# A change to a kernel

A Trainium2 kernel in raw Bass. Each change is traced through the code before it is run; then its result is given, and at the end why.

## The inputs

From the reference program:

~~~python
D_MODEL = 1024
BATCH = 1
SEQ = 1024
DEPTH = 1
DEC_BATCH = 8
DEC_SEQ = 8
PAST_LEN = 1024
PAGE_SIZE = 128
D_RNN = D_MODEL
N_RNN_BLOCKS = 8
RNN_BLOCK = D_RNN // N_RNN_BLOCKS
CONV_W = 4
RG_C = 8.0
N_HEADS = 8
HEAD_DIM = 64
KV_DIM = 2 * HEAD_DIM
D_ATTN = N_HEADS * KV_DIM
D_FF = 3 * D_MODEL
FFN_CONV_W = 3
N_BUCKETS = 32
MAX_DISTANCE = 128
Q_BLOCK = 128
EPS = 1e-6
D_IN = D_RNN + 3 * D_ATTN + 2 * D_MODEL
kernel_name = 'hawk_diffattn_gated_merge_convffn_step'
~~~

The reference program's inputs, by name, type and shape:

~~~text
x_prompt: float32 [1, 1024, 1024]
x_sample: float32 [8, 8, 1024]
cache_k: float32 [1, 80, 128, 8, 128]
cache_v: float32 [1, 80, 128, 8, 128]
page_table: int32 [8, 8]
state_rglru_h: float32 [1, 8, 1024]
state_rglru_conv: float32 [1, 8, 3, 1024]
state_ffn_conv: float32 [1, 8, 2, 6144]
w_in: float32 [1, 1024, 6144]
conv_w: float32 [1, 4, 1024]
conv_b: float32 [1, 1024]
rg_w_a: float32 [1, 8, 128, 128]
rg_b_a: float32 [1, 1024]
rg_w_x: float32 [1, 8, 128, 128]
rg_b_x: float32 [1, 1024]
rg_a_param: float32 [1, 1024]
lambda_q1: float32 [1, 64]
lambda_k1: float32 [1, 64]
lambda_q2: float32 [1, 64]
lambda_k2: float32 [1, 64]
subln_g: float32 [1, 128]
rel_bias: float32 [32, 8]
w_out: float32 [1, 1024, 1024]
norm_attn: float32 [1, 1024]
norm_ffn: float32 [1, 1024]
w_up: float32 [1, 1024, 6144]
ffn_conv_w: float32 [1, 3, 6144]
ffn_conv_b: float32 [1, 6144]
w_down: float32 [1, 3072, 1024]
norm_final: float32 [1024]
~~~

## The kernel

This version passes the check below. Parts that the changes do not touch are left out, as marked.

~~~python
import math
from contextlib import ExitStack, contextmanager
import numpy as np
import concourse.bass as bass
from concourse import mybir
F32 = mybir.dt.float32
F32R = mybir.dt.float32r
I32 = mybir.dt.int32
ALU = mybir.AluOpType
ACT = mybir.ActivationFunctionType
D = 1024
SEQ = 1024
# ... lines 13 to 20 left out
DFF = 3 * D
# ... lines 22 to 63 left out
def norm_tiles(nc, sb, sem, name, load, gain, dst_hi, dst_lo, ident, ps, NT=9):
# ... lines 65 to 154 left out
def setup(nc, sb, sem, ins, c):
# ... lines 156 to 195 left out
    with nc.Block() as block:
# ... lines 197 to 263 left out
        def _(dve):
# ... lines 265 to 277 left out
            dve.tensor_scalar(ltmp[:, 1:2], ltmp[:, 0:1], -LAMBDA_INIT, None, ALU.add).then_inc(s_nl, 1)
# ... lines 279 to 294 left out
            dve.tensor_scalar(sp_t[:, 2, :], sp_t[:, 1, :], 1.0, None, ALU.add).then_inc(s_w, 1)
            dve.wait_ge(s_ln, 1)
            link(dve.tensor_scalar(sp_t[:, 4, :], sp_t[:, 2, :], -1.0, None, ALU.add))
# ... lines 298 to 301 left out
            link(dve.tensor_tensor(sp_t[:, 4, :], sp_t[:, 4, :], sp_t[:, 0, :], ALU.add))
            link(dve.tensor_tensor(sp_t[:, 4, :], sp_t[:, 4, :], sp_t[:, 1, :], ALU.mult))
            link(dve.tensor_scalar(sp_t[:, 5, :], sp_t[:, 5, :], 0.0, None, ALU.max))
            link(dve.tensor_tensor(sp_t[:, 4, :], sp_t[:, 4, :], sp_t[:, 5, :], ALU.add))
# ... lines 306 to 337 left out
    return next(cc for cc, (off, n) in enumerate(CHUNKS) if off <= t < off + n)
def heads(nc, sb, sem, ins, outs, c):
    ps = c.ps
    ring = [ps[:, 0, :], ps[:, 1, :]]
    S = [ps[:, 2:4, :].rearrange("p a n -> p (a n)"), ps[:, 4:6, :].rearrange("p a n -> p (a n)")]
# ... lines 343 to 361 left out
    E = [sb("E0", [128, SEQ], F32), sb("E1", [128, SEQ], F32)]
# ... lines 363 to 434 left out
    str_done = sem("str_done")
# ... lines 436 to 465 left out
    with nc.Block() as block:
        @block.sync
        def _(sp):
# ... lines 469 to 479 left out
            def body(f, last):
# ... lines 481 to 486 left out
                for s in TURN:
# ... lines 488 to 508 left out
                    if s[0] == "ST":
                        sp.wait_ge(str_done, now(f, 1, 0))
# ... lines 511 to 536 left out
        def _(act):
# ... lines 538 to 549 left out
            def body(f, last):
# ... lines 551 to 556 left out
                for s in TURN:
# ... lines 558 to 655 left out
                    elif s[0] == "ST":
                        act.wait_ge(t_done, cur(f, NTB, TBANK[s]))
                        act.wait_ge(st_out, 64 * f + 64)
                        act.activation(st_rows[:, :], tb[0:NST, 0:128], ACT.Copy).then_inc(str_done, 1)
                        act.wait_ge(str_done, now(f, 1, 0))
# ... lines 661 to 692 left out
        def _(dve):
# ... lines 694 to 711 left out
            def body(f, last):
# ... lines 713 to 718 left out
                for s in TURN:
# ... lines 720 to 759 left out
                    elif s[0] == "P" and s[1] == XR:
# ... lines 761 to 765 left out
                        link(dve.tensor_scalar(xc[:, cc % 2, 0:np_], prompt[0], par("conv_w", 0), par("conv_b"),
                                               ALU.mult, ALU.add))
                        for k in range(1, CONV_W):
                            ins_ = dve.scalar_tensor_tensor(out=xc[:, cc % 2, 0:np_], in0=prompt[k], scalar=par("conv_w", k),
                                                            in1=xc[:, cc % 2, 0:np_], op0=ALU.mult, op1=ALU.add)
                            if k < CONV_W - 1 or cc == 2:
                                link(ins_)
                        if cc == 2:
                            samp = xc[:, cc % 2, np_:n].rearrange("p (b t) -> p b t", b=DEC_B)
                            link(dve.tensor_scalar(samp, xs[:, :, 0:DEC_T], par("conv_w", 0), par("conv_b"),
                                                   ALU.mult, ALU.add))
                            for k in range(1, CONV_W):
                                ins_ = dve.scalar_tensor_tensor(out=samp, in0=xs[:, :, k:k + DEC_T],
                                                                scalar=par("conv_w", k), in1=samp,
                                                                op0=ALU.mult, op1=ALU.add)
# ... lines 781 to 783 left out
                    elif s[0] == "P" and s[1] == GA:
# ... lines 785 to 787 left out
                        link(dve.scalar_tensor_tensor(out=ga[:, off:off + n], in0=mt[:, off:off + n], scalar=1.0,
                                                      in1=ga[:, off:off + n], op0=ALU.add, op1=ALU.mult))
# ... lines 790 to 801 left out
                    elif s[0] == "GE":
                        dve.wait_ge(ta_done, now(f, 1, 0))
                        dve.scalar_tensor_tensor(out=mg[:, :], in0=mg[:, :], scalar=1.0, in1=mt[:, :],
                                                 op0=ALU.add, op1=ALU.mult).then_inc(m2_done, 1)
                    elif s[0] == "GM":
# ... lines 807 to 814 left out
                        link(dve.tensor_tensor(b_s, b_s, tmp8[:, :], ALU.add))
                        link(dve.memset(a_s, 0.0))
                    elif s[0] == "GC":
                        link(dve.tensor_tensor_scan(ga[:, :], aa[:, :], gb[:, :], 0.0, ALU.mult, ALU.add))
# ... lines 819 to 835 left out
                    elif s[0] == "SM":
# ... lines 837 to 848 left out
                        for i in range(2):
                            dve.tensor_tensor_reduce(out=E[i][:, 0:n], in0=S[i][:, 0:n], in1=bias[:, c0:c0 + n],
                                                     scale=1.0, scalar=-3e38, op0=ALU.add, op1=ALU.max,
# ... lines 852 to 858 left out
                        dve.scalar_tensor_tensor(out=E[0][:, 0:n], in0=E[0][:, 0:n], scalar=rden[:, 0:1],
                                                 in1=E[1][:, 0:n], op0=ALU.mult, op1=ALU.add).then_inc(w_done, 1)
# ... lines 861 to 875 left out
                    elif s[0] == "FG":
                        dve.wait_ge(gb_done, now(f, 3, 2))
                        dve.wait_ge(on_done, cur(f, 4, 3))
                        link(dve.scalar_tensor_tensor(out=mg[:, 0:SEQ], in0=gb[:, 0:SEQ], scalar=1.0,
                                                      in1=mg[:, 0:SEQ], op0=ALU.add, op1=ALU.mult))
                        link(dve.scalar_tensor_tensor(out=mg[:, 0:SEQ], in0=ga[:, 0:SEQ], scalar=0.5,
                                                      in1=mg[:, 0:SEQ], op0=ALU.mult, op1=ALU.add))
                        link(dve.tensor_scalar(c.gb_new[:, bass.ds(f, 1), :].rearrange("p a n -> p (a n)"),
                                               gb[:, SEQ:NTOK], 0.5, 0.5, ALU.mult, ALU.add))
# ... lines 885 to 888 left out
        def _(pe):
# ... lines 890 to 892 left out
            def body(f, last):
                for s in TURN:
                    if s[0] == "P":
# ... lines 896 to 901 left out
                        for k in range(KT):
                            for i, (w, x) in enumerate(((w_hi, c.h_hi), (w_hi, c.h_lo), (w_lo, c.h_hi))):
                                last_ = pe.matmul(ring[e % 2][:, 0:n], w[:, g % 3, k, :], x[:, k, off:off + n],
                                                  start=(k == 0 and i == 0), stop=(k == KT - 1 and i == 2))
                        last_.then_inc(ring_done, 1)
                    elif s[0] == "G":
# ... lines 908 to 912 left out
                        for gi, part in enumerate(("r", "i")):
                            e = RING[s + (part,)]
                            ring_free_wait(pe, f, e)
                            for i, (w, x) in enumerate(((rg_hi, xc_hi), (rg_hi, xc_lo), (rg_lo, xc_hi))):
                                last_ = pe.matmul(ring[e % 2][:, 0:n], w[:, gi, :], x[:, cc % 2, 0:n],
                                                  start=(i == 0), stop=(i == 2))
                            last_.then_inc(ring_done, 1)
                    elif s[0] == "TR":
# ... lines 921 to 927 left out
                        for b, n, _ in blocks_of(cc):
                            last_ = pe.transpose(tb[0:n, b:b + 128], kvf[:, slot, b:b + n], c.ident[:, :])
                        last_.then_inc(t_done, 1)
# ... lines 931 to 935 left out
                    elif s[0] == "QK":
# ... lines 937 to 941 left out
                        for i in range(2):
                            part = slice(64 * i, 64 * i + 64)
                            for k0 in range(0, nk, 512):
                                n = min(512, nk - k0)
                                for x, (a, b) in enumerate(((q_hi, k_hi), (q_hi, k_lo), (q_lo, k_hi))):
                                    last_ = pe.matmul(S[i][:, k0:k0 + n], a[part, 128 * j:128 * (j + 1)],
                                                      b[part, k0:k0 + n], start=(x == 0), stop=(x == 2))
                        last_.then_inc(qk_done, 1)
                    elif s[0] == "TW":
# ... lines 951 to 954 left out
                        for b in range(nb):
                            kb = 4 * part + b
                            last_ = pe.transpose(tb[:, 128 * b:128 * (b + 1)], E[0][:, 128 * kb:128 * (kb + 1)],
                                                 c.ident[:, :])
                        last_.then_inc(t_done, 1)
                    elif s[0] == "PV":
# ... lines 961 to 964 left out
                        for kb in range(nkb):
                            if kb == 4:
                                pe.wait_ge(t_free, cur(f, NTB, TBANK[("TW", 2 * p + 1, 1)]))
                            for i, (v, w) in enumerate(((v_hi, wt_hi), (v_lo, wt_hi), (v_hi, wt_lo))):
                                last_ = pe.matmul(ob[:, 0:256], v[:, kb, :], w[:, kb, :],
                                                  start=(kb == 0 and i == 0), stop=(kb == nkb - 1 and i == 2))
                        last_.then_inc(pv_done, 1)
# ... lines 972 to 982 left out
def sampled(nc, sb, sem, ins, outs, c):
# ... lines 984 to 1062 left out
    with nc.Block() as block:
# ... lines 1064 to 1225 left out
        def _(dve):
# ... lines 1227 to 1235 left out
            link(dve.tensor_scalar(sgn[:, 0:1], c.neglam[:, :], -1.0, None, ALU.add))
            link(dve.tensor_tensor(sgn[:, 1:2], sgn[:, 0:1], sel[:, NS:NS + 1], ALU.mult))
            link(dve.tensor_scalar(sgn[:, 1:2], sgn[:, 1:2], 1.0, None, ALU.add))
# ... lines 1239 to 1249 left out
            def body(b, u):
# ... lines 1251 to 1274 left out
                if has(b, 0):
# ... lines 1276 to 1279 left out
                    dve.tensor_tensor_reduce(out=P[:, :].rearrange("p (a n) -> p a n", a=3), in0=S3,
                                             in1=sbias[:, :].rearrange("p (a n) -> p a n", a=3), scale=1.0,
                                             scalar=-3e38, op0=ALU.add, op1=ALU.max,
# ... lines 1283 to 1302 left out
            dve.tensor_tensor(mf, mf, of, ALU.add).then_inc(mgn_done, 1)
def out_projection(nc, sb, sem, ins, c):
# ... lines 1305 to 1340 left out
    with nc.Block() as block:
# ... lines 1342 to 1398 left out
        def _(dve):
# ... lines 1400 to 1413 left out
            def body(t, u):
# ... lines 1415 to 1426 left out
                if not (isinstance(t, int) and t > 8):
# ... lines 1428 to 1431 left out
                    dve.tensor_tensor(x2, x2, ps[0:n, 2 * u:2 * u + 2, :].rearrange("p a n -> p (a n)"),
                                      ALU.add).then_inc(x2_done, 1)
# ... lines 1434 to 1453 left out
                            for i, (m, w) in enumerate(((m_hi, w_hi), (m_hi, w_lo), (m_lo, w_hi))):
                                last = pe.matmul(ps[0:n, 2 * u + hf, :], m[:, u, k, 0:n], w[:, k, cols],
                                                 start=(k == 0 and i == 0), stop=(k == KT - 1 and i == 2))
                    last.then_inc(mm_done, 1)
                if not (isinstance(t, int) and t == 0):
                    s, v = t - 1, 1 - u
                    n = NS if isinstance(t, int) and t == 9 else 128
                    pe.wait_ge(xn_done, s + 1)
                    pe.wait_ge(h2lo_done, 2 * s + 2)
                    for q in range(2):
                        for k in range(4):
                            last = pe.transpose(ps[:, 4 + 2 * v + q, 128 * k:128 * k + n],
                                                xn[0:n, v, 512 * q + 128 * k:512 * q + 128 * (k + 1)],
                                                c.ident[0:n, 0:n])
                        last.then_inc(t_done, 1)
            all_turns(pe, body)
GF = 3
NG = DFF // 128 // GF
NT = 9
NUP = 6 * GF
def mixer(nc, sb, sem, ins, outs, c):
    ps = c.ps
    raw = sb("f_raw", [128, 3, KT, 128], F32)
    w_hi = sb("f_w_hi", [128, 2, KT, 128], F32R)
    w_lo = sb("f_w_lo", [128, 2, KT, 128], F32R)
    d_hi = sb("d_hi", [128, GF, D], F32R)
    d_lo = sb("d_lo", [128, GF, D], F32R)
    a_hi = sb("a_hi", [128, GF, NTOK], F32R)
    a_lo = sb("a_lo", [128, GF, NTOK], F32R)
    gl = sb("gl", [128, NTOK], F32)
    yc = sb("yc", [128, 3, 384], F32)
    carry = sb("f_carry", [128, 2, 2], F32)
    fst = sb("y_st", [128, NT, 3], F32)
    eps = sb("y_eps", [128, 1], F32)
    yn = [raw[:, u, :, :].rearrange("p k n -> p (k n)") for u in range(3)]
    gain = gl[:, 0:D]
    junk = yc[:, :, :].rearrange("p a n -> p (a n)")[:, 0:D]
    g_in = sem("y_g_in")
    eps_set = sem("y_eps_set")
    ssq_done = sem("y_ssq_done")
    std_done = sem("y_std_done")
    inv_done = sem("y_inv_done")
    yn_done = sem("y_yn_done")
    y_out = [sem(f"y_out{u}") for u in range(3)]
    yp, ys = flat(outs["y_prompt"]), flat(outs["y_sample"])
    fprm = sb("fprm", [128, 2, DFF // 128, FROW], F32)
    NST = (FCONV_W - 1) * (1 + DEC_B)
    stc = sb("f_stc", [128, 2 * GF, NST], F32)
    st_rows = sb("f_st_rows", [NST, 2, 128 * GF], F32)
    prm = sb("f_prm", [128, 2, FROW], F32)
    raw_in = [sem(f"f_raw_in{u}") for u in range(3)]
    prm_in = sem("f_prm_in")
    prm_done = sem("f_prm_done")
    whi_done = sem("f_whi_done")
    wlo_done = sem("f_wlo_done")
    dhi_done = sem("dhi_done")
    dlo_done = sem("dlo_done")
    up_done = sem("up_done")
    y_done = sem("f_y_done")
    cv_done = sem("cv_done")
    gl_done = sem("gl_done")
    av_done = sem("av_done")
    ahi_done = sem("ahi_done")
    alo_done = sem("alo_done")
    stc_done = sem("f_stc_done")
    st_t = sem("f_st_t")
    pe_settled = sem("f_pe_settled")
    sp_settled = sem("f_sp_settled")
    str_done = sem("f_str_done")
    st_out = sem("f_st_out")
    dn_done = sem("dn_done")
    add_done = sem("add_done")
    chain = sem("f_chain")
    LINKS = c.mixer_links
    w_up = ins["w_up"].rearrange("o (k p) n -> p (o k) n", p=128)
    w_dn = ins["w_down"].rearrange("o (k p) n -> p (o k) n", p=128)
    turn = []
    for j in range(GF):
        for p in range(2):
            for cc in range(3):
# ... lines 1534 to 1541 stand in the diff
                    turn.append(("DW", GF - 1))
    raws = [s for s in turn if s[0] in ("W", "DW")]
    NRAW = len(raws)
    def all_turns(eng, body):
        body(0)
        with eng.Fori(1, NG - 1) as f:
            body(f)
        body(NG - 1)
    def first(f):
        return isinstance(f, int) and f == 0
    def last_(f):
        return isinstance(f, int) and f == NG - 1
    def wait_before(eng, semaphore, f, per, i, back):
        if not (first(f) and i - back < 0):
            eng.wait_ge(semaphore, per * f + i - back + 1)
    with nc.Block() as block:
        @block.sync
        def _(sp):
            sp.dma_start(fprm[:, :, :, :], c.fprm_dram.rearrange("p (a k r) -> p a k r", a=2, r=FROW))\
              .then_inc(prm_in, 16)
            def load(f, r):
                kind, i = raws[r % NRAW]
                f = f + r // NRAW
                if kind == "W":
                    f = f + i // (2 * GF)
                    i = i % (2 * GF)
                    col = 128 * GF * f + (128 * (i // 2) + DFF * (i % 2))
                    sp.dma_start(raw[:, (r + 1) % 3, :, :], w_up[:, :, bass.ds(col, 128)])\
                      .then_inc(raw_in[(r + 1) % 3], 16)
                else:
                    sp.dma_start(raw[:, (r + 1) % 3, :, :].rearrange("p k n -> p (k n)"),
                                 w_dn[:, bass.ds(GF * f + i, 1), :].rearrange("p a n -> p (a n)"))\
                      .then_inc(raw_in[(r + 1) % 3], 16)
            sp.dma_start(raw[:, 0, :, :], w_up[:, :, 0:128]).then_inc(raw_in[0], 16)
            load(0, 0)
            load(0, 1)
            def store_states(f):
                sp.wait_ge(str_done, f + 1)
                sp.sem_inc(sp_settled, 1)
                for p in range(2):
                    col = 128 * GF * f + DFF * p
                    sp.dma_start(flat(outs["ffn_conv_prompt"])[:, bass.ds(col, 128 * GF)],
                                 st_rows[0:2, p, :]).then_inc(st_out, 16)
                    sp.dma_start(flat(outs["ffn_conv_sample"])[:, bass.ds(col, 128 * GF)],
                                 st_rows[2:NST, p, :]).then_inc(st_out, 16)
            def body(f):
                r = 0
                for s in turn:
                    if s[0] in ("W", "DW"):
                        if not (last_(f) and (r + 2 >= NRAW or raws[r + 2] == ("W", 2 * GF))):
                            kind, i = raws[r - 1] if r > 0 else ("W", 0) if first(f) else ("DW", -1)
                            if kind == "W":
                                sp.wait_ge(wlo_done, 2 * GF * f + i + 1)
                            else:
# ... lines 1596 to 1602 stand in the diff
            sp.dma_start(gain, broadcast_row(ins["norm_final"], 128)).then_inc(g_in, 16)
            for t in range(NT):
                sp.wait_ge(yn_done, t + 1)
                if t < NT - 1:
                    sp.dma_start(yp[128 * t:128 * (t + 1), :], yn[t % 3]).then_inc(y_out[t % 3], 16)
                else:
                    sp.dma_start(ys[:, :], yn[t % 3][0:NS]).then_inc(y_out[t % 3], 16)
            store_states(NG - 1)
            for u in range(3):
                sp.wait_ge(y_out[u], 48)
            sp.wait_ge(st_out, 64 * NG)
        def raw_wait(eng, f, r):
# ... lines 1615 to 1638 stand in the diff
                                      c.ident[:, :])
                l_.then_inc(st_t, 1)
            def body(f):
                e = 0
                for s in turn:
                    if s[0] == "U":
                        j, p, cc = s[1:]
                        off, n = CHUNKS[cc]
                        if cc == 0:
                            pe.wait_ge(wlo_done, 2 * GF * f + 2 * j + p + 1)
                        wait_before(pe, cv_done, f, NUP, e, 6)
                        for k in range(KT):
                            for i, (w, x) in enumerate(((w_hi, c.h2_hi), (w_hi, c.h2_lo), (w_lo, c.h2_hi))):
                                l_ = pe.matmul(ps[:, e % 6, 0:n], w[:, p, k, :], x[:, k, off:off + n],
                                               start=(k == 0 and i == 0), stop=(k == KT - 1 and i == 2))
# ... lines 1654 to 1662 stand in the diff
            def split_up(f, i, r):
                raw_wait(act, f, r)
                if not (first(f) and i < 2):
                    act.wait_ge(up_done, NUP * f + 3 * (i - 1))
                act.activation(w_hi[:, i % 2, :, :], raw[:, (r + 1) % 3, :, :], ACT.Copy).then_inc(whi_done, 1)
            split_up(0, 0, -1)
            def state_rows(f):
                act.wait_ge(st_t, f + 1)
                if not first(f):
                    act.wait_ge(st_out, 64 * f)
                act.activation(st_rows[:, :, :], ps[0:NST, 6:8, 0:128 * GF], ACT.Copy).then_inc(str_done, 1)
            def finish(f, e):
                j, p, cc = e // 6, e // 3 % 2, e % 3
                off, n = CHUNKS[cc]
                if p == 0:
                    act.wait_ge(cv_done, NUP * f + e + 1)
                    wait_before(act, av_done, f, 3 * GF, 3 * j + cc, 3)
                    act.activation(gl[:, off:off + n], yc[:, e % 3, 0:n], ACT.Gelu_apprx_tanh)\
# ... lines 1681 to 1688 stand in the diff
                e = r = 0
                for s in turn:
                    if s[0] == "W":
# ... lines 1692 to 1698 stand in the diff
                        raw_wait(act, f, r)
                        if j == 0 and not first(f):
                            act.wait_ge(dn_done, 2 * NT * f)
                        act.activation(d_hi[:, j, :], raw[:, (r + 1) % 3, :, :].rearrange("p k n -> p (k n)"),
                                       ACT.Copy).then_inc(dhi_done, 1)
                        r += 1
                    elif s[0] == "U":
                        j, p, cc = s[1:]
                        off, n = CHUNKS[cc]
                        act.wait_ge(up_done, NUP * f + e + 1)
                        act.wait_ge(prm_done, 2 * GF * f + 2 * j + p + 1)
                        if p == 1:
                            act.wait_ge(gl_done, 3 * GF * f + 3 * j + cc + 1)
                        else:
                            wait_before(act, av_done, f, 3 * GF, 3 * j + cc, 3)
                            wait_before(act, ahi_done, f, 3 * GF, 3 * j + cc, 3)
                            wait_before(act, alo_done, f, 3 * GF, 3 * j + cc, 3)
                        act.activation(yc[:, e % 3, 0:n], ps[:, e % 6, 0:n], ACT.Identity,
                                       bias=prm[:, p, FCONV_W:FCONV_W + 1],
                                       scale=prm[:, p, FCONV_W - 1:FCONV_W]).then_inc(y_done, 1)
                        if e > 0:
                            finish(f, e - 1)
                        elif not first(f):
                            finish(f - 1, NUP - 1)
                        e += 1
            all_turns(act, body)
            finish(NG - 1, NUP - 1)
            act.wait_ge(eps_set, 1)
            act.wait_ge(alo_done, 3 * GF * NG)
            for t in range(NT):
                n = NS if t == NT - 1 else 128
                act.wait_ge(add_done, 2 * NT * (NG - 1) + 2 * t + 4)
                act.activation(junk[0:n], c.x2[0:n, t, :], ACT.Square, accum_out=fst[0:n, t, 0:1])\
                   .then_inc(ssq_done, 1)
                act.wait_ge(ssq_done, t + 1)
                act.activation(fst[0:n, t, 1:2], fst[0:n, t, 0:1], ACT.Sqrt, bias=eps[0:n, :], scale=1.0 / D)\
                   .then_inc(std_done, 1)
            state_rows(NG - 1)
        @block.vector
        def _(dve):
            dve.sem_inc(add_done, 2)
            dve.memset(eps[:, :], EPS).then_inc(eps_set, 1)
            dve.wait_ge(prm_in, 16)
            def norm(t):
                n = NS if t == NT - 1 else 128
                dve.wait_ge(std_done, t + 1)
                dve.reciprocal(fst[0:n, t, 2:3], fst[0:n, t, 1:2]).then_inc(inv_done, 1)
                dve.wait_ge(inv_done, t + 1)
                if t >= 3:
# ... lines 1748 to 1755 stand in the diff
                        x2 = c.x2[0:n, t, 512 * hf:512 * (hf + 1)]
                        dve.wait_ge(dn_done, 2 * NT * f + e + 1)
                        dve.tensor_tensor(x2, x2, ps[0:n, 6 + e % 2, :], ALU.add).then_inc(add_done, 1)
                    if last_(f) and t == 0:
# ... lines 1760 to 1766 stand in the diff
                dve.tensor_tensor(w_lo[:, i % 2, :, :], raw[:, (r + 1) % 3, :, :], w_hi[:, i % 2, :, :].bitcast(F32),
                                  ALU.subtract).then_inc(wlo_done, 1)
            split_up(0, 0, -1)
            def low_part(f, e):
                j, p, cc = e // 6, e // 3 % 2, e % 3
                off, n = CHUNKS[cc]
                if p == 1:
                    dve.wait_ge(ahi_done, 3 * GF * f + 3 * j + cc + 1)
                    dve.tensor_tensor(a_lo[:, j, off:off + n], yc[:, e % 3, 0:n],
                                      a_hi[:, j, off:off + n].bitcast(F32), ALU.subtract).then_inc(alo_done, 1)
            def body(f):
                n_ = [0]
                def link(ins_):
                    n_[0] += 1
                    ins_.then_inc(chain, 1)
                    dve.wait_ge(chain, LINKS * f + n_[0])
                e = m = r = 0
                for s in turn:
                    if s[0] == "W":
                        if not (s[1] == 2 * GF and last_(f)):
                            split_up(f, s[1], r)
                        r += 1
                    elif s[0] == "DW":
                        j = s[1]
                        dve.wait_ge(dhi_done, GF * f + j + 1)
                        dve.tensor_tensor(d_lo[:, j, :], raw[:, (r + 1) % 3, :, :].rearrange("p k n -> p (k n)"),
# ... lines 1793 to 1799 stand in the diff
                        np_ = PROMPT_OF[cc]
                        x = ps[:, e % 6, :]
                        y = yc[:, e % 3, :]
                        w = [prm[:, p, k:k + 1] for k in range(FCONV_W)]
                        if cc == 0:
                            if not (first(f) and 2 * j + p < 2):
                                dve.wait_ge(y_done, NUP * f + 3 * (2 * j + p - 1))
                            dve.tensor_copy(prm[:, p, :], fprm[:, p, bass.ds(GF * f + j, 1), :]
                                            .rearrange("p a n -> p (a n)")).then_inc(prm_done, 1)
                            dve.wait_ge(prm_done, 2 * GF * f + 2 * j + p + 1)
                        dve.wait_ge(y_done, NUP * f + e + 1)
                        link(dve.scalar_tensor_tensor(out=y[:, 1:np_], in0=x[:, 0:np_ - 1], scalar=w[1],
                                                      in1=y[:, 1:np_], op0=ALU.mult, op1=ALU.add))
                        link(dve.scalar_tensor_tensor(out=y[:, 2:np_], in0=x[:, 0:np_ - 2], scalar=w[0],
                                                      in1=y[:, 2:np_], op0=ALU.mult, op1=ALU.add))
                        if cc > 0:
                            old = carry[:, (cc - 1) % 2, :]
                            link(dve.scalar_tensor_tensor(out=y[:, 0:2], in0=old, scalar=w[0], in1=y[:, 0:2],
                                                          op0=ALU.mult, op1=ALU.add))
                            link(dve.scalar_tensor_tensor(out=y[:, 0:1], in0=old[:, 1:2], scalar=w[1],
                                                          in1=y[:, 0:1], op0=ALU.mult, op1=ALU.add))
                        if cc < 2:
                            link(dve.tensor_copy(carry[:, cc % 2, :], x[:, np_ - 2:np_]))
                        else:
                            xs = x[:, np_:n].rearrange("p (b t) -> p b t", b=DEC_B)
                            ys = y[:, np_:n].rearrange("p (b t) -> p b t", b=DEC_B)
                            state = prm[:, p, FCONV_W + 1:FROW].rearrange("p (b t) -> p b t", b=DEC_B)
                            for out_, in_, k in ((ys[:, :, 1:], xs[:, :, 0:DEC_T - 1], 1),
                                                 (ys[:, :, 2:], xs[:, :, 0:DEC_T - 2], 0),
                                                 (ys[:, :, 0:2], state, 0), (ys[:, :, 0:1], state[:, :, 1:2], 1)):
                                link(dve.scalar_tensor_tensor(out=out_, in0=in_, scalar=w[k], in1=out_,
                                                              op0=ALU.mult, op1=ALU.add))
                            if m == 0 and not first(f):
                                dve.wait_ge(st_t, f)
                            link(dve.tensor_copy(stc[:, m, 0:2], x[:, np_ - 2:np_]))
                            dve.tensor_copy(stc[:, m, 2:NST].rearrange("p (b t) -> p b t", b=DEC_B),
                                            xs[:, :, DEC_T - 2:DEC_T]).then_inc(stc_done, 1)
                            dve.wait_ge(stc_done, 2 * GF * f + m + 1)
                            m += 1
                        dve.sem_inc(cv_done, 1)
                        if p == 1:
                            dve.wait_ge(gl_done, 3 * GF * f + 3 * j + cc + 1)
                            dve.tensor_tensor(y[:, 0:n], y[:, 0:n], gl[:, off:off + n], ALU.mult).then_inc(av_done, 1)
                        if e > 0:
                            low_part(f, e - 1)
                        elif not first(f):
                            low_part(f - 1, NUP - 1)
                        e += 1
# ... lines 1848 to 1854 stand in the diff
          "norm_ffn", "w_up", "ffn_conv_w", "ffn_conv_b", "w_down", "norm_final"]
OUTPUTS = [("y_prompt", (1, SEQ, D)), ("y_sample", (DEC_B, DEC_T, D)),
           ("k_rows_prompt", (1, 1, SEQ, H, KV)), ("v_rows_prompt", (1, 1, SEQ, H, KV)),
           ("k_rows_sample", (1, DEC_B, DEC_T, H, KV)), ("v_rows_sample", (1, DEC_B, DEC_T, H, KV)),
           ("rglru_h_prompt", (1, 1, D)), ("rglru_h_sample", (1, DEC_B, D)),
           ("rglru_conv_prompt", (1, 1, CONV_W - 1, D)), ("rglru_conv_sample", (1, DEC_B, CONV_W - 1, D)),
           ("ffn_conv_prompt", (1, 1, FCONV_W - 1, 2 * DFF)),
           ("ffn_conv_sample", (1, DEC_B, FCONV_W - 1, 2 * DFF))]
class Shared:
    pass
def build(nc, ins, outs):
    c = Shared()
    c.bias_rows_dram = nc.dram_tensor("bias_rows_dram", (H, NU), F32, kind="Internal").ap()
    c.bias_tiles_dram = nc.dram_tensor("bias_tiles_dram", (H, 128, BW), F32, kind="Internal").ap()
    c.fprm_dram = nc.dram_tensor("fprm_dram", (128, 2 * DFF // 128 * FROW), F32, kind="Internal").ap()
    c.sbias_dram = nc.dram_tensor("sbias_dram", (1, 128, NKEYS), F32, kind="Internal").ap()
    c.merged_dram = nc.dram_tensor("merged_dram", (H, 128, NTOK), F32, kind="Internal").ap()
    with ExitStack() as whole:
        def scope(stack):
            return lambda name, shape, dt: stack.enter_context(nc.sbuf_tensor(name, shape, dt))
        @contextmanager
        def semaphores():
            with ExitStack() as stack:
                mine = []
                def sem(name):
                    mine.append(stack.enter_context(nc.semaphore(name)))
                    return mine[-1]
                yield sem
                with nc.Block() as block:
                    @block.gpsimd
                    def _(pool):
                        for s in mine:
                            pool.sem_clear(s)
        sb = scope(whole)
        c.ps = whole.enter_context(nc.psum_tensor("ps", [128, 8, 512], F32))
        c.tiles_out = whole.enter_context(nc.semaphore("tiles_out"))
        c.ident = sb("ident", [128, 128], F32)
        c.ones = sb("ones", [128, 128], F32)
        c.prm = sb("prm", [128, KT, NROW + 1], F32)
        c.gsub = sb("gsub", [128, 1], F32)
        c.gsub_half = sb("gsub_half", [128, 1], F32)
        c.neglam = sb("neglam", [128, 1], F32)
        c.mixer_links = MIXER_LINKS
        c.links = (DVE_LINKS_HEADS, ACT_LINKS_HEADS)
        with ExitStack() as part, semaphores() as sem:
            setup(nc, scope(part), sem, ins, c)
        upto_merge = ExitStack()
        c.q_new = scope(upto_merge)("q_new", [128, H, NS], F32)
        c.k_new = scope(upto_merge)("k_new", [128, H, NS], F32)
        c.gb_new = scope(upto_merge)("gb_new", [128, H, NS], F32)
        with ExitStack() as part:
            c.h_hi = scope(part)("h_hi", [128, KT, NTOK], F32R)
            c.h_lo = scope(part)("h_lo", [128, KT, NTOK], F32R)
            xp = flat(ins["x_prompt"])
            xsm = flat(ins["x_sample"])
            def load(eng, t, dst):
                if isinstance(t, int):
                    return eng.dma_start(dst, xsm[:, :])
                return eng.dma_start(dst, xp[bass.ds(128 * t, 128), :])
            with ExitStack() as inner, semaphores() as sem:
                norm_tiles(nc, scope(inner), sem, "n1", load, ins["norm_attn"], c.h_hi, c.h_lo, c.ident, c.ps)
            with ExitStack() as inner, semaphores() as sem:
                heads(nc, scope(inner), sem, ins, outs, c)
        with ExitStack() as part, semaphores() as sem:
            sampled(nc, scope(part), sem, ins, outs, c)
        upto_merge.close()
        with ExitStack() as part:
            c.x2 = scope(part)("x2", [128, NT, D], F32)
            c.h2_hi = scope(part)("h2_hi", [128, KT, NTOK], F32R)
            c.h2_lo = scope(part)("h2_lo", [128, KT, NTOK], F32R)
            with ExitStack() as inner, semaphores() as sem:
                out_projection(nc, scope(inner), sem, ins, c)
            with ExitStack() as inner, semaphores() as sem:
                mixer(nc, scope(inner), sem, ins, outs, c)
MIXER_LINKS = 102
DVE_LINKS_HEADS = 56
ACT_LINKS_HEADS = 8
def kernel(**inputs):
    import concourse.bacc as bacc
    from concourse.bass_utils import run_bass_kernel_spmd
# ... lines 1935 to 1947 left out
~~~

## The check

Each version is built for the chip and then run in the instruction-level simulator with its race detector on. The run must end, and the outputs must be finite and agree with the reference within bounds. A version can fail by a data race, a semaphore race, a deadlock, NaN or inf, wrong values, a read of memory that it has not written, or a refusal by the build. The simulator fills memory that was never written with NaN and refuses most reads of bytes that still belong to an earlier tile. The race detector takes semaphore waits and drains, with what follows from them, as order. Queue order serves between TensorE's matmuls and transposes, except in the row-tile case below; on another engine it does not order a compute instruction's write after an earlier compute instruction's read, whatever the distance. It also counts as data races, when nothing orders them, two engines on one PSUM bank and 32-partition quadrant, reads included; two matmuls from different row tiles of one tiling mode into one bank and quadrant; and two Pool instructions in which different Q7 cores both read or both write the same 16 partitions, the cores being counted from each operand's start partition. A wait on an engine's compute instruction covers its earlier compute instructions. Most reads of SBUF or PSUM bytes last written under another tensor's name are refused, padding included.

## Change 1, to the kernel above

~~~diff
--- before.py
+++ after.py
@@ -1534,8 +1534,8 @@
                 if cc == 0:
                     turn.append(("W", 2 * j + p + 1))
                 turn.append(("U", j, p, cc))
-                if j == 0 and p == 0 and cc == 1:
-                    turn.append(("DN",))
+                if j == 0 and p == 0:
+                    turn.append(("DN", cc))
                 if j > 0 and p == 0 and cc == 1:
                     turn.append(("DW", j - 1))
                 if j == GF - 1 and p == 1 and cc == 1:
@@ -1596,7 +1596,7 @@
                                 sp.wait_ge(dlo_done, GF * f + i + 1)
                             load(f, r + 2)
                         r += 1
-                    if s[0] == "DN" and not first(f):
+                    if s == ("DN", 1) and not first(f):
                         store_states(f - 1)
             all_turns(sp, body)
             sp.wait_ge(av_done, 3 * GF * NG)
@@ -1615,24 +1615,26 @@
             eng.wait_ge(raw_in[(r + 1) % 3], 16 * (NRAW // 3) * f + 16 * ((r + 1) // 3) + 16)
         @block.tensor
         def _(pe):
-            def down(f):
-                pe.wait_ge(alo_done, 3 * GF * (f + 1))
+            def down(f, third):
+                pe.wait_ge(alo_done, 3 * GF * (f + 1) - 2 + third)
                 pe.wait_ge(dlo_done, GF * (f + 1))
-                for t in range(NT):
+                for t in range(3 * third, 3 * third + 3):
                     n = NS if t == NT - 1 else 128
                     for hf in range(2):
                         e = 2 * t + hf
                         pe.wait_ge(add_done, 2 * NT * f + e + 1)
-                        if e == 0 and not first(f):
-                            pe.wait_ge(str_done, f)
+                        if e == 12 and not last_(f):
+                            pe.wait_ge(str_done, f + 1)
                         for j in range(GF):
                             for i, (a, w) in enumerate(((a_hi, d_hi), (a_hi, d_lo), (a_lo, d_hi))):
                                 l_ = pe.matmul(ps[0:n, 6 + e % 2, :], a[:, j, 128 * t:128 * t + n],
                                                w[:, j, 512 * hf:512 * (hf + 1)],
                                                start=(j == 0 and i == 0), stop=(j == GF - 1 and i == 2))
                         l_.then_inc(dn_done, 1)
+                if third != (2 if last_(f) else 1):
+                    return
                 pe.wait_ge(stc_done, 2 * GF * (f + 1))
-                pe.wait_ge(add_done, 2 * NT * (f + 1) + 2)
+                pe.wait_ge(add_done, 2 * NT * f + 2 + (2 * NT if last_(f) else 12))
                 pe.sem_inc(pe_settled, 1)
                 for i in range(2 * GF):
                     l_ = pe.transpose(ps[0:NST, 6 + i % 2, 128 * (i // 2):128 * (i // 2 + 1)], stc[:, i, :],
@@ -1654,9 +1656,10 @@
                         l_.then_inc(up_done, 1)
                         e += 1
                     elif s[0] == "DN" and not first(f):
-                        down(f - 1)
+                        down(f - 1, s[1])
             all_turns(pe, body)
-            down(NG - 1)
+            for third in range(3):
+                down(NG - 1, third)
         @block.scalar
         def _(act):
             act.wait_ge(prm_in, 16)
@@ -1681,8 +1684,8 @@
                        .then_inc(gl_done, 1)
                 else:
                     act.wait_ge(av_done, 3 * GF * f + 3 * j + cc + 1)
-                    if j == 0 and cc == 0 and not first(f):
-                        act.wait_ge(dn_done, 2 * NT * f)
+                    if j == 0 and not first(f):
+                        act.wait_ge(dn_done, 2 * NT * (f - 1) + 6 * cc + 6)
                     act.activation(a_hi[:, j, off:off + n], yc[:, e % 3, 0:n], ACT.Copy)\
                        .then_inc(ahi_done, 1)
             def body(f):
@@ -1692,7 +1695,7 @@
                         if not (s[1] == 2 * GF and last_(f)):
                             split_up(f, s[1], r)
                         r += 1
-                    elif s[0] == "DN" and not first(f):
+                    elif s == ("DN", 1) and not first(f):
                         state_rows(f - 1)
                     elif s[0] == "DW":
                         j = s[1]
@@ -1748,8 +1751,8 @@
                     dve.wait_ge(y_out[t % 3], 16 * (t // 3))
                 dve.scalar_tensor_tensor(out=yn[t % 3][0:n], in0=c.x2[0:n, t, :], scalar=fst[0:n, t, 2:3],
                                          in1=gain[0:n], op0=ALU.mult, op1=ALU.mult).then_inc(yn_done, 1)
-            def add(f):
-                for t in range(NT):
+            def add(f, third):
+                for t in range(3 * third, 3 * third + 3):
                     n = NS if t == NT - 1 else 128
                     for hf in range(2):
                         e = 2 * t + hf
@@ -1760,7 +1763,7 @@
                         dve.wait_ge(g_in, 16)
                     if last_(f) and t > 0:
                         norm(t - 1)
-                if last_(f):
+                if last_(f) and third == 2:
                     norm(NT - 1)
             def split_up(f, i, r):
                 dve.wait_ge(whi_done, 2 * GF * f + i + 1)
@@ -1793,7 +1796,7 @@
                                           d_hi[:, j, :].bitcast(F32), ALU.subtract).then_inc(dlo_done, 1)
                         r += 1
                     elif s[0] == "DN" and not first(f):
-                        add(f - 1)
+                        add(f - 1, s[1])
                     elif s[0] == "U":
                         j, p, cc = s[1:]
                         off, n = CHUNKS[cc]
@@ -1848,7 +1851,8 @@
                 assert n_[0] == LINKS, ("MIXER_LINKS", n_[0])
             all_turns(dve, body)
             low_part(NG - 1, NUP - 1)
-            add(NG - 1)
+            for third in range(3):
+                add(NG - 1, third)
 INPUTS = ["x_prompt", "x_sample", "cache_k", "cache_v", "page_table", "state_rglru_h", "state_rglru_conv",
           "state_ffn_conv", "w_in", "conv_w", "conv_b", "rg_w_a", "rg_b_a", "rg_w_x", "rg_b_x", "rg_a_param",
           "lambda_q1", "lambda_k1", "lambda_q2", "lambda_k2", "subln_g", "rel_bias", "w_out", "norm_attn",
~~~

### Trace

1. Hunks in order.
- Turn list: one `("DN",)` after U(0,0,1) becomes `("DN", cc)` after each of U(0,0,0), U(0,0,1), U(0,0,2).
- SP: `store_states` at `("DN", 1)` only.
- PE: `down(f, third)` covers t = 3·third to 3·third+2. It touches a_hi, a_lo, d_hi, d_lo, PSUM banks 6 and 7, and alo_done, add_done, str_done, dn_done, stc_done, st_t. The str_done wait moves from e == 0 to e == 12, and the transposes follow third 1 (third 2 at the end).
- PE calls: `down(f - 1, s[1])`, then three calls for NG-1.
- ACT: the a_hi guard on dn_done becomes one wait per chunk; `state_rows` at `("DN", 1)`.
- DVE: `add(f, third)`, with `norm(NT - 1)` only after third 2.

2. Constants: GF=3, DFF=3072, so NG=8; NUP=18; NT=9; tile 8 has NS=64 rows, since 64 samples complete NTOK=1088. The CHUNKS line is left out. yc is 384 wide and three chunks cover 1088 columns, and chunk 2 holds the samples. Chunks of 384, 384, 320 fit, and then chunk cc is tiles 3cc to 3cc+2. The sizes cannot be read directly, which leaves a small doubt.

3. Does third 0 read activations that are not yet written? The wait is `alo_done, 3 * GF * (f + 1) - 2 + third`. For f=0 it is 7, 8, 9. alo_done rises once per (j, cc) in low_part order, so 7 is (j=2, cc=0), 8 is cc=1, 9 is cc=2. All j for that chunk are then in, and a_lo follows `ahi_done`, which covers a_hi. The whole of d is guarded by `dlo_done, GF * (f + 1)`. The reads are covered for chunk-aligned thirds.

4. Can a_hi be overwritten too early in the next turn? In `finish(f, e)` with p=1, j=0, the wait is `dn_done, 2 * NT * (f - 1) + 6 * cc + 6`. For f=1 that is 6, 12, 18. dn_done reaches 6 after e=0..5 of down(0), which is tiles 0 to 2; 12 after tiles 3 to 5; 18 after tiles 6 to 8. Each chunk is therefore freed exactly. For j=1 and j=2, ACT has already passed the 18 wait at cc=2. a_lo on DVE is written after `ahi_done` for the same chunk, so it inherits that order. d_hi still waits `dn_done, 2 * NT * f` at j == 0.

5. Banks 6 and 7 in an ordinary turn, f=0 run inside body 1. add_done starts at 2. For e=0 the wait is 1, for e=2 it is 3, meaning one add done (e=0, same bank 6). At e=11 the wait is 12, so adds through e=9 are done. After third 1 the transposes wait `add_done` ≥ 2 + 12 = 14, so adds 0 to 11 are finished and DVE no longer reads either bank. The transposes then write banks 6 and 7, and ACT reads them after `st_t` ≥ 1.

6. Does e=12 write bank 6 while ACT reads it? `if e == 12 and not last_(f)` waits str_done ≥ f+1 = 1, incremented by that very `state_rows(0)`. The e=13 matmul in bank 7 is later on PE's queue. DVE's add 12 needs dn_done 13. So ACT, PE and DVE take the banks in turn.

7. The removed e == 0 wait on str_done: does turn f+1 lose it? For middle f, e=12 of the previous f already waited on the same activation, and PE proceeds in order past that wait. For f=7 the predecessor f=6 is not last, so it waited str_done ≥ 7. For f=7 itself e=12 has no wait, but no transposes come between thirds there; they follow third 2 with add_done ≥ 126+2+18 = 146, which is 2 plus all 144 adds. `last_` of a Fori expression is false; body(7) passes 6, also false. The final `state_rows(NG - 1)` waits st_t ≥ 8, the eighth set.

8. Accumulation: could a transpose disturb an open group? Every group e runs from start to stop within its loop, before the transposes, and e=12 opens with start=True. The Trainium skill's PSUM page says such a first matmul clears the bits of its bank and quadrants and overwrites, so the transposes leave no residue.

9. Deadlock, body f=1. PE: U0, DN0, U1, DN1, U2, DN2. DVE: U0 (with low_part(0,17)), add third 0, U1, add third 1, U2, add third 2. ACT: U0 with finish(0,17), U1 with finish(1,0), state_rows(0), U2.
- PE third 0 needs alo 7 (DVE turn 0, e=16) and add counts from DVE's third 0. DVE reaches that after U0, needing ACT's U0 and finish(0,17). Those need up_done 19 from PE's U0 and av_done 9 from turn 0.
- PE third 1 needs DVE's third 1, after U1, whose y_done comes from ACT's U1, issued ahead of state_rows.
- ACT's state_rows then gets st_t from PE. PE's U2 needs only cv_done six back.
- PE third 2 needs str_done 1 from ACT, which does not need DVE's third 2. It also needs alo 9, given in DVE's U0.
- DVE's U2, m == 0, waits st_t ≥ 1 before rewriting stc; PE's transposes need DVE only up to add third 1. No cycle.

10. Does SP stall? store_states(0) waits str_done 1 at `("DN", 1)`. The weights PE needs up to that point, those for p=0 and the last turn's d_hi and d_lo, are loaded and split earlier, so SP is not on the path. For f ≥ 1, `state_rows` waits `st_out, 64 * f`, raised by four stores of 16 per turn, issued one turn before. st_rows is thus free.

11. stc: stc_done ≥ 6(f+1) precedes the transposes; the next write waits st_t. No change in either count, since transposes still run once per f. pe_settled rises once per f too, and no printed line waits on it.

12. x2 across turns on DVE: add e of turn f waits dn_done 18f+e+1, and PE first waited add_done 18f+e+1, which includes the previous turn's add e. So the in-place update is ordered through PE, not by DVE's queue.

13. The ending: thirds 0, 1, 2 with f=7. Third 2 needs alo 72, from `low_part(NG - 1, NUP - 1)` placed before the adds. norm(t-1) still runs after the adds of t, across thirds: norm(2) at t=3 in third 1. norm waits std_done, which ACT gives after add_done 126+2t+4, all earlier adds. norm(8) occurs once, under `third == 2`. ACT is not waiting on PE's transposes until after its nine tiles. Nothing blocks.

14. Build matters: `s == ("DN", 1)` compares tuples; SP's r counter sees only W and DW, so NRAW and load order hold. DVE link calls are untouched, so MIXER_LINKS=102 stands. No storage is added and no operand changes kind.

15. Weighing: each moved wait counts to the intended instruction on the first, middle and last trips. The riskiest new access is the e=12 matmul into bank 6 just after the states' transposes; it is closed by `pe.wait_ge(str_done, f + 1)`. The remaining doubt is the unseen CHUNKS. The forecast is a pass.

Verdict before the run: it passes the check (chance of passing: 90 in 100).

### Result

The version passed the check. It also gave the right result on a Trainium2 chip.

## Why change 1 passed

A near version deadlocked:

~~~text
DeadlockException: Deadlock detected!
simulate(): machine quiescent with 24 timeline(s) still parked — deadlock:
  core 0 I-10665: parked on SemWait { wait: SyncWait { sync_type: semaphore, id: 134, ant_name: Some("add_done"), wait_mode: sem_ge_reg, wait_value: None, wait_reg: Some("PE_tmp_10662") }, receive_overhead_ns: 29 }
  core 0 I-12279: parked on SemWait { wait: SyncWait { sync_type: semaphore, id: 112, ant_name: Some("up_done"), wait_mode: sem_ge_reg, wait_value: None, wait_reg: Some("Activation_tmp_12275") }, receive_overhead_ns: 4 }
[cut]
~~~

From that version to this one:

~~~diff
--- before.py
+++ after.py
@@ -1535,6 +1535,6 @@
                     turn.append(("W", 2 * j + p + 1))
                 turn.append(("U", j, p, cc))
-                if (p, cc) in ((0, 1), (0, 2), (1, 0)) and j == 0:
-                    turn.append(("DN", 3 * p + cc - 1))
+                if j == 0 and p == 0:
+                    turn.append(("DN", cc))
                 if j > 0 and p == 0 and cc == 1:
                     turn.append(("DW", j - 1))
@@ -1597,5 +1597,5 @@
                             load(f, r + 2)
                         r += 1
-                    if s == ("DN", 2) and not first(f):
+                    if s == ("DN", 1) and not first(f):
                         store_states(f - 1)
             all_turns(sp, body)
@@ -1624,6 +1624,6 @@
                         e = 2 * t + hf
                         pe.wait_ge(add_done, 2 * NT * f + e + 1)
-                        if e == 0 and not first(f):
-                            pe.wait_ge(str_done, f)
+                        if e == 12 and not last_(f):
+                            pe.wait_ge(str_done, f + 1)
                         for j in range(GF):
                             for i, (a, w) in enumerate(((a_hi, d_hi), (a_hi, d_lo), (a_lo, d_hi))):
@@ -1632,8 +1632,8 @@
                                                start=(j == 0 and i == 0), stop=(j == GF - 1 and i == 2))
                         l_.then_inc(dn_done, 1)
-                if third < 2:
+                if third != (2 if last_(f) else 1):
                     return
                 pe.wait_ge(stc_done, 2 * GF * (f + 1))
-                pe.wait_ge(add_done, 2 * NT * (f + 1) + 2)
+                pe.wait_ge(add_done, 2 * NT * f + 2 + (2 * NT if last_(f) else 12))
                 pe.sem_inc(pe_settled, 1)
                 for i in range(2 * GF):
@@ -1696,5 +1696,5 @@
                             split_up(f, s[1], r)
                         r += 1
-                    elif s == ("DN", 2) and not first(f):
+                    elif s == ("DN", 1) and not first(f):
                         state_rows(f - 1)
                     elif s[0] == "DW":
~~~

The order could most easily break at DVE's U(0,0,2). There `if m == 0 and not first(f):` makes it wait `st_t` ≥ f before rewriting `stc`, so PE's transposes of the last turn must not need any later DVE work.

Here `turn.append(("DN", cc))` puts thirds 0 and 1 before that U. The transposes follow third 1 and wait only for 12 adds, through `2 * NT * f + 2 + (2 * NT if last_(f) else 12)`. `if e == 12 and not last_(f):` then keeps third 2 out of banks 6 and 7 until ACT has copied them.

The near version put third 0 after U(0,0,1), third 1 after U(0,0,2) and third 2 after U(0,1,0), and transposed after all 18 adds. DVE stops at U(0,0,2) on `st_t` with 6 adds of the turn done. For f=0, `add_done` is 8, and PE in third 1 needs 9 at e=8. ACT waits for the `up_done` of U(0,1,0), which PE issues after third 1. This fits I-10665 on `add_done` and I-12279 on `up_done`; DVE's entry is cut, so its place is likely.

The rule comes from the code: each queue runs in order, and a wait must not depend on that queue's own later work. The original kernel was safe because its whole `DN` preceded U(0,0,2).

The trace in hindsight. Step 9 decided it: U2's `st_t` wait needs PE's transposes, which "need DVE only up to add third 1". That is exactly the cycle the near version closed. Steps 5 to 7 recount correctly: the transposes wait for 14 when f=0, e=12 waits for `str_done` 1, and the last turn waits for 146. Step 4's values 6, 12 and 18 also hold. Step 2 rested on the left-out CHUNKS; the version passed in the simulator, and the chip run separately gave the right result.

To carry over. When a phase is split and interleaved with other work, check each wait between the pieces: its producer must not need a piece that the waiting queue issues later, and a shared bank needs its reader awaited before the next piece.
